# A change to a kernel

A Trainium2 kernel in Tile for eight cores. Each change is traced through the code before it is run; then its result is given, and at the end why.

## The inputs

From the reference program:

~~~python
D_MODEL = 1024
BATCH = 1
SEQ = 2048
DEPTH = 1
GRID_W = 64
CTX_LEN = 256
M_HEADS = 4
M_HEAD_DIM = D_MODEL // M_HEADS
M_WIDTH = M_HEADS * M_HEAD_DIM
P_GROUPS = 4
P_WIDTH = D_MODEL // 2
P_GROUP_DIM = P_WIDTH // P_GROUPS
POOL_WINDOWS = (2, 4, 8, 16)
CHUNK = 128
N_DIR = 2
N_GATE_COLS = N_DIR * 2 * M_HEADS
N_BRANCH = 2
IN_SIZES = (M_WIDTH, M_WIDTH, M_WIDTH, M_WIDTH, M_WIDTH, N_GATE_COLS, P_WIDTH, P_WIDTH, N_BRANCH * D_MODEL)
IN_WIDTH = sum(IN_SIZES)
EPS = 1e-6
M_INIT = -1e30
kernel_name = 'hybrid_mlstm_pool_flow_block'
_drawn_inputs = setup_float32
def setup_float32(seed: int = 0) -> dict:
    key = jax.random.key(0)
    ks = jax.random.split(key, 20)
    def nrm(k, shape, s):
        return jax.random.normal(k, shape, jnp.float32) * s
    i_b = nrm(ks[8], (DEPTH, N_DIR, 1, M_HEADS), 0.1)
    f_b = jnp.linspace(3.0, 6.0, M_HEADS, dtype=jnp.float32) + nrm(ks[9], (DEPTH, N_DIR, 1, M_HEADS), 0.1)
    return {
        'x': nrm(ks[0], (BATCH, SEQ, D_MODEL), 1.0),
        'c': nrm(ks[1], (BATCH, D_MODEL), 1.0),
        'ctx': nrm(ks[2], (BATCH, CTX_LEN, D_MODEL), 1.0),
        'c_ctx': nrm(ks[3], (D_MODEL,), 1.0),
        'norm_w': 1.0 + nrm(ks[4], (DEPTH, D_MODEL), 0.02),
        'ada_w': nrm(ks[5], (DEPTH, D_MODEL, 3 * D_MODEL), 0.5 * D_MODEL ** -0.5),
        'ada_b': nrm(ks[6], (DEPTH, 3 * D_MODEL), 0.01),
        'in_w': nrm(ks[7], (DEPTH, D_MODEL, IN_WIDTH), D_MODEL ** -0.5),
        'gate_b': jnp.concatenate([i_b, f_b], axis=2).reshape(DEPTH, N_GATE_COLS),
        'head_norm_w': 1.0 + nrm(ks[10], (DEPTH, M_WIDTH), 0.02),
        'pool_w': nrm(ks[11], (DEPTH, P_GROUPS, P_GROUP_DIM, P_GROUP_DIM), P_GROUP_DIM ** -0.5),
        'pool_scale': 1.0 + nrm(ks[12], (DEPTH, P_WIDTH), 0.1),
        'branch_m_w': nrm(ks[13], (DEPTH, M_WIDTH, D_MODEL), M_WIDTH ** -0.5),
        'branch_p_w': nrm(ks[14], (DEPTH, P_WIDTH, D_MODEL), P_WIDTH ** -0.5),
        'out_w': nrm(ks[15], (DEPTH, D_MODEL, D_MODEL), D_MODEL ** -0.5),
        'final_norm_w': 1.0 + nrm(ks[16], (D_MODEL,), 0.02),
    }
def setup_float32(seed=0):
    import zlib
    import numpy as np
    out = dict(_drawn_inputs(seed))
    spreads = {}
    factors = {'ctx': 22.337,
     'c_ctx': 39.923,
     'norm_w': 8.0,
     'ada_b': 8.0,
     'head_norm_w': 64.0,
     'pool_scale': 5.643,
     'final_norm_w': 8.224}
    for name, (base, spread) in spreads.items():
        noise = np.random.default_rng([zlib.crc32(name.encode()), seed]).standard_normal(out[name].shape)
        drawn = base * np.exp(spread * noise) if base else spread * noise
        out[name] = __import__('jax').numpy.asarray(drawn.astype(out[name].dtype))
    for name, factor in factors.items():
        out[name] = (out[name] * factor).astype(out[name].dtype)
    return out
def setup_inputs():
    return {k: jnp.asarray(v).astype(jnp.bfloat16) for k, v in setup_float32(0).items()}
~~~

## The kernel

This version passes the check below. Parts that the changes do not touch are left out, as marked.

~~~python
import numpy as np
import ml_dtypes
import concourse.bass as bass
import concourse.tile as tile
from concourse import mybir
from concourse.libnrt import PhysicalAddress, get_dma_mask_from_physical, logical_to_physical_core_id
from concourse.kernels.custom_comms.mesh import (
    tile_mesh_allgather_device,
    tile_mesh_alltoall_device,
)
F32 = mybir.dt.float32
BF = mybir.dt.bfloat16
HF = mybir.dt.float16
LOG512 = 9 * 0.6931471805599453
ACT = mybir.ActivationFunctionType
OP = mybir.AluOpType
CORES = ("core_a", "core_b", "hbm")
GROUPS = [list(range(8))]
POOL_W = (2, 4, 8, 16)
SHARED = dict(
    xr="xin", mg="xin", mT="xin", os="xs", xs="xs", m1="xs", junk="xin",
    ev="wa", to="wa", gz="wa", pm="xin", mx="wa", tz="wa", pw="wa", num="wa", hh="xs", y="xs", dg="wa", jk="junk",
)
BUFS = dict(xin=3, xs=3, wa=5, C=3, ss=6)
NEG = -1e30
EPS = 1e-6
def input_shard_spec():
    return {
        "ada_w": (None, None, CORES),
        "ada_b": (None, CORES),
    }
def _window(q, w, n):
    return max(q - w // 2, 0), min(q + w - w // 2, n)
def _pool_tables():
    col = np.zeros((8, 128, 2, 128), np.float32)
    cnt = np.zeros((8, 128, 16), np.float32)
    for r in range(8):
        s, w = r % 2, POOL_W[r // 2]
        def place(half, local):
            return local if half == 0 else 2047 - local
        for kind, half in ((0, s), (1, 1 - s)):
            for p in range(128):
                c = place(half, p) % 64
                r2 = p // 64 if kind == 0 else 1 - p // 64
                for c2 in range(64):
                    lo, hi = _window(place(s, c2) % 64, w, 64)
                    if lo <= c < hi:
                        col[r, p, kind, 64 * r2 + c2] = 1.0 / (hi - lo)
        for q in range(16):
            lo, hi = _window(place(s, 64 * q) // 64, w, 32)
            cnt[r, :, q] = 1.0 / (hi - lo)
    return col.reshape(8, 128, 256), cnt
def kernel(tc, ins, outs):
    nc = tc.nc
    V, S, G, T, SP = nc.vector, nc.scalar, nc.gpsimd, nc.tensor, nc.sync
    bf = ml_dtypes.bfloat16
    eye = np.eye(128, dtype=np.float32)
    rev = slice(None, None, -1)
    col_t, cnt_t = _pool_tables()
    table = np.zeros((8, 128, 656), np.float32)
    for r in range(8):
        half = [
            eye.astype(bf).view(np.uint16), eye[::-1].astype(bf).view(np.uint16), (-eye).astype(bf).view(np.uint16),
            eye.astype(np.float16).view(np.uint16), eye[::-1].astype(np.float16).view(np.uint16),
            (eye if r % 2 == 0 else eye[::-1]).astype(np.float16).view(np.uint16),
        ]
        packed = np.ascontiguousarray(np.concatenate(half, axis=1)).view(np.float32)
        table[r, :, 0:384] = packed
        table[r, :, 384:512] = eye
        table[r, :, 512:640] = np.ascontiguousarray(col_t[r].astype(bf)).view(np.float32)
        table[r, :, 640:656] = cnt_t[r]
    d_tab = nc.inline_tensor(np.ascontiguousarray(table.reshape(1024, 656).view(np.int32)), name="c_tab")
    x, ctx = ins["x"], ins["ctx"]
    in_w = ins["in_w"][0].rearrange("(k p) c -> p k c", p=128)
    vpid = V.partition_id()
    vs = V.snap(vpid % 2)
    vh = V.snap(vpid // 2)
    partner = V.snap(vh * 2 + (1 - vs))
    with (
        tc.sbuf_pool(name="per", bufs=1) as per,
        tc.sbuf_pool(name="wk", bufs=2) as wk,
        tc.tile_pool(name="dr", bufs=1, space=bass.MemoryType.DRAM) as dr,
# ... lines 83 to 88 left out
    ):
        def P(shape, dt, name, tag=None):
            return per.tile(shape, dt, name=name, tag=tag or name)
        def W_(shape, dt, name, bufs=2):
            tag = SHARED.get(name, name)
            return wk.tile(shape, dt, name=name, tag=tag, bufs=BUFS.get(tag, bufs))
        def MM(shape=(128, 512)):
            return pmm.tile(list(shape), F32, name="mm", tag="mm")
        def TR(dt=BF):
            return ptr.tile([128, 8, 128], dt, name="tr", tag="tr")
        def SM(shape, dt=F32):
            return psm.tile(list(shape), dt, name="sm", tag="sm")
        nhalf = P([128, 1], F32, "nhalf")
        V.memset(nhalf[:], -0.5)
        def rsqrt(t, eps):
            V.tensor_scalar(t[:], t[:], eps, None, OP.add)
            return G.tensor_tensor(t[:], t[:], nhalf[:], OP.pow)
        wrm = P([128, 512], BF, "wrm", tag="tz0")
        V.memset(wrm[:], 0.5)
        def keep_warm(n):
            m = MM()
            for i in range(n):
                T.matmul(m[:], wrm[:, 0:128], wrm[:], start=i == 0, stop=i == n - 1)
# ... lines 112 to 116 left out
        S.dma_start(out=vecs[0:8, :], in_=ins["c"][0, :].rearrange("(k p) -> k p", p=128))
        SP.dma_start(out=ada[:, 0:4, :], in_=ada_w[:, 0:4, :])
        S.dma_start(out=vecs[8:16, :], in_=ins["c_ctx"][:].rearrange("(k p) -> k p", p=128))
        warm = P([128, 1], F32, "warm")
        S.activation(warm[:], nhalf[:], ACT.Tanh)
        SP.dma_start(out=ada[:, 4:8, :], in_=ada_w[:, 4:8, :])
        pid = SP.partition_id()
        s_ = SP.snap(pid % 2)
        h_ = SP.snap(pid // 2)
        S.dma_start(out=vecs[16:19, :], in_=ins["ada_b"][0, :].rearrange("(k p) -> k p", p=128))
        S.dma_start(out=vecs[19:27, :], in_=ins["norm_w"][0, :].rearrange("(k p) -> k p", p=128))
        tab = P([128, 384], I32, "tab")
        SP.dma_start(out=tab[:, 0:64], in_=d_tab[bass.ds(pid * 128, 128), 0:64])
        cbv = tab[:, 0:192].bitcast(BF)
        ident, exch, negi = cbv[:, 0:128], cbv[:, 128:256], cbv[:, 256:384]
        chv = tab[:, 192:384].bitcast(HF)
        identh, exchh, perm = chv[:, 0:128], chv[:, 128:256], chv[:, 256:384]
        xT = P([128, 8, 1024], HF, "xT", tag="t16")
        cT = P([128, 8, 256], HF, "cT", tag="t4")
        fT = P([128, 8, 256], HF, "fT")
        xraw = P([128, 8, 1024], BF, "xraw", tag="cb16")
        wqp = P([128, 8, 528], BF, "wqp", tag="t8q")
        gbb = P([128, 16], BF, "gbb")
        wkv = P([128, 8, 512], BF, "wkv", tag="t8a")
        for i in range(8):
            SP.dma_start(out=xraw[:, i, :], in_=x[0, bass.ds(s_ * (1920 - 256 * i) + 128 * i, 128), :])
            if i == 3:
                SP.dma_start(out=tab[:, 64:384], in_=d_tab[bass.ds(pid * 128, 128), 64:384])
                SP.dma_start(out=gbb[:], in_=ins["gate_b"][0, :].partition_broadcast(128))
                SP.dma_start(out=wqp[:, :, 384:400], in_=in_w[:, :, 5120:5136])
                SP.dma_start(out=wqp[:, :, 256:384], in_=in_w[:, :, bass.ds(h_ * 128 + 5136, 128)])
                SP.dma_start(out=wkv[:, :, 0:256], in_=in_w[:, :, bass.ds(h_ * 256 + 1024, 256)])
                SP.dma_start(out=wkv[:, :, 256:512], in_=in_w[:, :, bass.ds(h_ * 256 + 2048, 256)])
        vec2 = P([3, 128], BF, "vec2")
        SP.dma_start(out=vec2[0:2, :], in_=ins["head_norm_w"][0, bass.ds(h_ * 256, 256)].rearrange("(k p) -> k p", p=128))
        SP.dma_start(out=vec2[2:3, :], in_=ins["pool_scale"][0:1, bass.ds(h_ * 128, 128)])
        th = P([16, 128], F32, "th")
        S.activation(th[:], vecs[0:16, :], ACT.Tanh, scale=0.5)
        V.scalar_tensor_tensor(vecs[0:16, :], th[:], 1.0, vecs[0:16, :], OP.add, OP.mult)
        vps = SM([128, 16], BF)
        T.transpose(vps[:], vecs[0:16, :], ident[0:16, 0:16])
        sT = P([128, 16], BF, "sT")
        V.tensor_copy(sT[:], vps[:])
        vps = SM([128, 27], BF)
        T.transpose(vps[:], vecs[0:27, :], ident[0:27, 0:27])
        vT = P([128, 30], F32, "vT")
        V.tensor_copy(vT[:, 0:27], vps[:])
# ... lines 164 to 169 left out
        for b in range(3):
            V.tensor_scalar(mod[:, 2 * b : 2 * b + 2], mps[:, 2 * b : 2 * b + 2], 0.5, vT[:, 16 + b : 17 + b], OP.mult, OP.add)
        craw = P([128, 2, 1024], BF, "craw", tag="t8n")
        mall = P([128, 8, 6], F32, "mall")
        tile_mesh_allgather_device(tc, mall[:], mod[:], "R p f -> S p R f", replica_groups=GROUPS)
        mv = mall[:].rearrange("p r f -> p (r f)").rearrange("p (b v) -> p b v", v=2)
        for j in range(2):
            SP.dma_start(out=craw[:, j, :], in_=ctx[0, bass.ds(s_ * (128 - 256 * j) + 128 * j, 128), :])
        tabf = P([128, 272], I32, "tabf")
        SP.dma_start(out=tabf[:], in_=d_tab[bass.ds(pid * 128, 128), 384:656])
        eyef = tabf[:, 0:128].bitcast(F32)
        colf = tabf[:, 128:256].bitcast(BF)
        rcnt = tabf[:, 256:272].bitcast(F32)
        SP.dma_start(out=wqp[:, :, 0:256], in_=in_w[:, :, bass.ds(h_ * 256, 256)])
        xfin = []
        for i in range(2):
            t = P([128, 1024], BF, f"xf{i}")
            SP.dma_start(out=t[:], in_=x[0, bass.ds(pid * 128 if i == 0 else 1920 - pid * 128, 128), :])
            xfin.append(t)
        SP.dma_start(out=wqp[:, :, 400:528], in_=in_w[:, :, bass.ds(h_ * 128 + 5648, 128)])
        woz = P([128, 8, 512], BF, "woz", tag="t8w")
        SP.dma_start(out=woz[:, :, 0:256], in_=in_w[:, :, bass.ds(h_ * 256 + 3072, 256)])
        SP.dma_start(out=woz[:, :, 256:512], in_=in_w[:, :, bass.ds(h_ * 256 + 4096, 256)])
        plw = P([128, 128], BF, "plw")
        SP.dma_start(out=plw[:], in_=ins["pool_w"][0].rearrange("g c d -> (g c) d")[bass.ds(h_ * 128, 128), :])
        last_pow = [None]
        def nt_pair(name):
            return P([128, 2], F32, name)
        def nt_square(src, ss, on_act):
            junk = W_([128, 1024], BF, "junk")
            if on_act:
                S.activation(junk[:], src, ACT.Square, accum_out=ss)
            else:
                V.scalar_tensor_tensor(junk[:], src, 1.0, src, OP.mult, OP.mult, accum_out=ss)
        def nt_root(ss):
            if last_pow[0] is None:
                G.tensor_scalar(ss[:], ss[:], 1024 * EPS, None, OP.add)
            else:
                with tc.issue_after(last_pow[0].ins):
                    G.tensor_scalar(ss[:], ss[:], 1024 * EPS, None, OP.add)
            last_pow[0] = G.tensor_tensor(ss[:], ss[:], nhalf[:].to_broadcast([128, 2]), OP.pow)
        def nt_mul(src, ss):
            xs = W_([128, 1024], HF, "xs")
            V.tensor_scalar(xs[:], src, ss, 32.0, OP.mult, OP.mult)
            return xs
        def nt_scale(src, ss, pm, mm=False, xs=None):
            xs = nt_mul(src, ss) if xs is None else xs
            tp = pmm.tile([128, 8, 128], HF, name="mm", tag="mm") if mm else TR(HF)
            for k in range(8):
                T.transpose(tp[:, k, :], xs[:, k * 128 : k * 128 + 128], pm)
            return tp
        def nt_out(tp, dst, i, on_act):
            (S.copy if on_act else V.tensor_copy)(dst[:, :, i * 128 : i * 128 + 128], tp[:])
        jobs = [(xraw[:, i, :], xT, i) for i in range(8)] + [(craw[:, j, :], cT, j) for j in range(2)]
        ssp = [nt_pair(f"ssp{n}") for n in range(6)]
        tps = {}
        aff = P([128, 2, 8], F32, "aff")
        def affine(dst, v, sl, split):
            for k in range(8):
                o = dst[:, k, sl]
                if split and k >= 6 and dst is xT:
                    G.tensor_scalar(o, o, aff[:, v, k : k + 1], mv[:, k, v : v + 1], OP.mult, OP.add)
                elif split and k >= 5:
                    S.activation(o, o, ACT.Identity, scale=aff[:, v, k : k + 1], bias=mv[:, k, v : v + 1])
                else:
                    V.tensor_scalar(o, o, aff[:, v, k : k + 1], mv[:, k, v : v + 1], OP.mult, OP.add)
        kv = P([128, 10, 514], HF, "kv", tag="kv")
        V.memset(kv[:, :, 512:513], 1.0 / 32)
        gall = P([128, 10, 16], F32, "gall")
        gsel = P([128, 4, 10], F32, "gsel")
        psb = P([128, 12, 128], BF, "psb")
        def lhs(t, k):
            return xT[:, k, t * 128 : t * 128 + 128] if t < 8 else cT[:, k, (t - 8) * 128 : (t - 8) * 128 + 128]
        def mm_gp(t):
            g = MM([128, 144])
            n0 = 0 if t < 8 else 128
            for k in range(8):
                T.matmul(g[:, n0:144], lhs(t, k), wqp[:, k, 256 + n0 : 400], start=k == 0, stop=k == 7)
            return g
        def ev_gp(t, g):
            V.tensor_tensor(gall[:, t, :], g[:, 128:144], gbb[:], OP.add)
            if t < 8:
                S.copy(psb[:, t, :], g[:, 0:128])
        def proj_gp(t):
            ev_gp(t, mm_gp(t))
        def mm_kv(t):
            m = MM()
            for k in range(8):
                T.matmul(m[:], lhs(t, k), wkv[:, k, :], start=k == 0, stop=k == 7)
            return m
        def ev_kv(t, m):
            S.copy(kv[:, t, 0:256], m[:, 0:256])
            V.tensor_scalar(kv[:, t, 256:512], m[:, 256:512], 1.0 / 32, None, OP.mult)
        def proj_kv(t):
            ev_kv(t, mm_kv(t))
        Pl = P([128, 5, 32, 64], HF, "Pl", tag="t20")
        G.memset(Pl[:, 0, 0:8, :], 0.0)
        def pool_cols(b):
            m = MM()
            for j in range(4):
                i = 4 * b + j
                kind = i // 8
                T.matmul(m[:, j * 128 : j * 128 + 128], psb[:, i if i < 8 else 19 - i, :], colf[:, kind * 128 : kind * 128 + 128], start=True, stop=True)
            S.copy(Pl[:, 0, 8 + 8 * b : 16 + 8 * b, :].rearrange("p a b -> p (a b)"), m[:])
        mix = {}
        def pool_mean():
            t = W_([128, 16, 64], HF, "xs")
            V.tensor_tensor(
                t[:], Pl[:, bass.ds(V.snap(vh + 1), 1), bass.ds(V.snap(vs + 8), 16), :].rearrange("p o a b -> p (o a) b"),
                rcnt.unsqueeze(2).to_broadcast([128, 16, 64]), OP.mult,
            )
            mix["mean"] = t
        def pool_mix():
            tp = TR()
            for i in range(8):
                T.transpose(tp[:, i, :], psb[:, i, :], ident)
            mx = W_([128, 1024], BF, "xs")
            V.tensor_tensor(mx[:], mix["mean"][:].rearrange("p a b -> p (a b)"), tp[:].rearrange("p a b -> p (a b)"), OP.subtract)
            mix["mx"] = mx
        qT = P([128, 2, 1024], HF, "qT")
        kT = P([128, 2, 1024], HF, "kT")
        def proj_q(j, n):
            m = MM()
            for k in range(8):
                T.matmul(m[:], wqp[:, k, j * 128 : j * 128 + 128], xT[:, k, n * 512 : n * 512 + 512], start=k == 0, stop=k == 7)
            S.mul(qT[:, j, n * 512 : n * 512 + 512], m[:], 1.0 / 256)
        def trans_k(n):
            tp = TR(HF)
            for c in range(4):
                for j in range(2):
                    T.transpose(tp[:, j * 4 + c, :], kv[:, 4 * n + c, j * 128 : j * 128 + 128], identh)
            V.tensor_copy(kT[:, :, n * 512 : n * 512 + 512], tp[:].rearrange("p (j c) t -> p j (c t)", j=2))
        Gt = P([128, 8, 256], BF, "Gt")
        late = []
        def flush():
            while late:
                late.pop(0)()
        def proj_oz(t):
            m = MM()
            for k in range(8):
                T.matmul(m[:], lhs(t, k), woz[:, k, :], start=k == 0, stop=k == 7)
            to = W_([128, 512], BF, "to")
            S.activation(to[:], m[:], ACT.Tanh, scale=0.5)
            def gate():
                gz = W_([128, 256], F32, "gz")
                V.scalar_tensor_tensor(gz[:], to[:, 0:256], 1.0, m[:, 256:512], OP.add, OP.mult)
                V.scalar_tensor_tensor(Gt[:, t, :], to[:, 256:512], 1.0, gz[:], OP.add, OP.mult)
            late.append(gate)
        tzs = [P([128, 512], BF, f"tz{b}") for b in range(2)]
        def proj_zp(blk):
            z = MM()
            for k in range(8):
                T.matmul(z[:], wqp[:, k, 400:528], xT[:, k, blk * 512 : blk * 512 + 512], start=k == 0, stop=k == 7)
            tz = W_([128, 512], BF, "to")
            S.activation(tz[:], z[:], ACT.Tanh, scale=0.5)
            late.append(lambda: V.scalar_tensor_tensor(tzs[blk][:], tz[:], 1.0, z[:], OP.add, OP.mult))
        tga = None
        def proj_g(*parts):
            m = MM()
            o = 0
            for hf, i, a, b in parts:
                dst = m[:, o : o + b - a]
                for k in range(8):
                    w = wgA[a // 512][:, k, a % 512 : a % 512 + b - a] if hf == 0 else wgBt[:, k, a:b]
                    T.matmul(dst, fT[:, k, i * 128 : i * 128 + 128], w, start=k == 0, stop=k == 7)
                late.append(lambda dst=dst, c=hf * 1024 + a, i=i: S.activation(tga[:, i, c : c + dst.shape[-1]], dst, ACT.Tanh, scale=0.5))
                o += b - a
        def sq(i, on_act=True):
            nt_square(jobs[i][0], ssp[i // 2][:, i % 2 : i % 2 + 1], on_act)
        def xs_mul(i):
            return nt_mul(jobs[i][0], ssp[i // 2][:, i % 2 : i % 2 + 1])
        def xs(i, scaled=None):
            pm = perm if i < 10 else identh if i == 10 else exchh
            tps[i] = nt_scale(jobs[i][0], ssp[i // 2][:, i % 2 : i % 2 + 1], pm, i in (1, 3, 5, 7), scaled)
        def xo(i, on_act):
            nt_out(tps.pop(i), jobs[i][1], jobs[i][2], on_act)
        jobs += [(xfin[i][:], fT, i) for i in range(2)]
        sq(0)
        sq(1, False)
        nt_root(ssp[0])
        sq(2)
        sq(3)
        nt_root(ssp[1])
        for i in range(4):
            xs(i)
        keep_warm(4)
        xo(0, True)
        xo(1, False)
        for v in range(2):
            V.scalar_tensor_tensor(aff[:, v, :], mv[:, 8:16, v], 1.0, vT[:, 19:27], OP.add, OP.mult)
        xo(2, True)
        tp = tps.pop(3)
        S.copy(xT[:, 5:8, 384:512], tp[:, 5:8, :])
        affine(xT, 0, slice(0, 256), True)
        V.tensor_copy(xT[:, 0:5, 384:512], tp[:, 0:5, :])
        g = [mm_gp(t) for t in range(2)]
        affine(xT, 0, slice(256, 512), True)
        g += [mm_gp(t) for t in range(2, 4)]
        sq(4)
        sq(5, False)
        nt_root(ssp[2])
        sq(6)
        sq(7)
# ... lines 373 to 400 left out
        for t in range(4, 8):
            ev_gp(t, g[t - 4])
        gps = SM([8, 128])
        T.transpose(gps[:], mv[:, 16:24, 0], eyef)
        m4 = mm_kv(4)
        xo(8, False)
        xo(9, True)
        grow = P([8, 128], BF, "grow", tag="th")
        V.tensor_scalar(grow[:], gps[:], 0.5, None, OP.mult)
        dG = dr.tile([8, 128], BF, name="dG")
        SP.dma_start(out=dG[:], in_=grow[:])
        affine(cT, 1, slice(0, 256), True)
        vps = SM([128, 3], BF)
        T.transpose(vps[:], vec2[:], ident[0:3, 0:3])
        m5 = mm_kv(5)
        ev_kv(4, m4)
        V.tensor_copy(vT[:, 27:30], vps[:])
        hn4 = P([128, 3], F32, "hn4")
        V.tensor_scalar(hn4[:, 0:2], vT[:, 27:29], 4.0, None, OP.mult)
        V.tensor_scalar(hn4[:, 2:3], vT[:, 29:30], 0.5, None, OP.mult)
        def own_p():
            V.tensor_copy(psb[:, 8:12, :].rearrange("p a b -> p (a b)"), pr[:, bass.ds(partner, 1), :])
        pr = P([128, 8, 512], BF, "pr", tag="t8p")
        tile_mesh_allgather_device(tc, pr[:], psb[:, 4:8, :].rearrange("p a b -> p (a b)"), "R p f -> S p R f", replica_groups=GROUPS)
        for t in (8, 9):
            proj_gp(t)
        m6 = mm_kv(6)
        for q, off in enumerate((vs * 8 + vh, vs * 8 + vh + 4, vh + 8 - vs * 8, vh + 12 - vs * 8)):
            V.tensor_copy(gsel[:, q, :], gall[:, :, bass.ds(V.snap(off), 1)])
        ev_kv(5, m5)
        ev_kv(6, m6)
        gr = SM([10, 4, 128])
        for q in range(4):
            T.transpose(gr[:, q, :], gsel[:, q, :], eyef)
        rows = P([10, 4, 128], F32, "rows")
        V.tensor_copy(rows[:], gr[:])
        fpre = rows[:, 1:4:2, :]
        lf = P([10, 2, 128], F32, "lf")
        V.scalar_tensor_tensor(lf[:], fpre, -1.0, fpre, OP.mult, OP.max)
        S.activation(lf[:], lf[:], ACT.Exp, scale=-1.0)
        S.activation(lf[:], lf[:], ACT.Ln, bias=1.0)
        wgA = [P([128, 8, 512], BF, f"wgA{n}", tag=f"t8w{n}") for n in range(2)]
        for n in range(2):
            SP.dma_start(out=wgA[n][:], in_=in_w[:, :, 6160 + 512 * n : 6672 + 512 * n])
        fnw = P([128, 1024], BF, "fnw")
        SP.dma_start(out=fnw[:], in_=ins["final_norm_w"][:].partition_broadcast(128))
        proj_kv(8)
        own_p()
        pool_cols(0)
        m9 = mm_kv(9)
        m7 = mm_kv(7)
        V.scalar_tensor_tensor(lf[:], fpre, 0.0, lf[:], OP.min, OP.subtract)
        zero = P([10, 128], F32, "zero", tag="th")
        V.memset(zero[:], 0.0)
        b_ = P([10, 2, 128], F32, "b_")
        a_ = P([10, 2, 128], F32, "a_")
        cm = P([10, 2, 128], F32, "cm")
        V.tensor_tensor_scan(b_[:, 0, :], lf[:, 0, :], zero[:], 0.0, OP.add, OP.add)
        V.tensor_tensor_scan(b_[:, 1, rev], lf[:, 1, rev], zero[:], 0.0, OP.add, OP.add)
        V.tensor_tensor(a_[:], rows[:, 0:4:2, :], b_[:], OP.subtract)
        V.tensor_tensor_scan(cm[:, 0, :], a_[:, 0, :], a_[:, 0, :], NEG, OP.max, OP.max)
        V.tensor_tensor_scan(cm[:, 1, rev], a_[:, 1, rev], a_[:, 1, rev], NEG, OP.max, OP.max)
        ev_kv(9, m9)
        ev_kv(7, m7)
        er = SM([1, 4, 10])
        for q, col in enumerate((cm[:, 0, 127:128], b_[:, 0, 127:128], cm[:, 1, 0:1], b_[:, 1, 0:1])):
            T.transpose(er[:, q, :], col, eyef[0:10, 0:10])
        ends = P([1, 4, 10], F32, "ends")
        V.tensor_copy(ends[:], er[:])
        mn = P([1, 2, 10], F32, "mn")
        mp = P([1, 2, 10], F32, "mp")
        V.memset(mn[:], 0.0)
        V.memset(mp[:], NEG)
        V.tensor_tensor_scan(mn[:, 0, 8:10], ends[:, 0, 8:10], ends[:, 1, 8:10], NEG, OP.max, OP.add)
        V.tensor_tensor_scan(mn[:, 0, 0:8], ends[:, 0, 0:8], ends[:, 1, 0:8], mn[:, 0, 9:10], OP.max, OP.add)
        msend = P([1, 8], F32, "msend")
        V.tensor_copy(msend[:], mn[:, 0, 0:8])
        mrecv = P([1, 8, 8], F32, "mrecv")
        tile_mesh_allgather_device(tc, mrecv[:], msend[:], "R p f -> S p R f", replica_groups=GROUPS)
        V.tensor_copy(mp[:, 0, 9:10], mn[:, 0, 8:9])
        V.tensor_copy(mp[:, 0, 0:1], mn[:, 0, 9:10])
        V.tensor_copy(mp[:, 0, 1:8], mn[:, 0, 0:7])
        ones1 = P([1, 128], F32, "ones1")
        V.memset(ones1[:], 1.0)
        dcr = P([1, 2, 10], F32, "dcr")
        dec = P([1, 2, 10], F32, "dec")
        mcol = P([10, 2, 2], F32, "mcol")
        decb = P([128, 2, 10], F32, "decb")
        tri = P([10, 2, 3, 128], F32, "tri")
        qc = P([128, 2, 3, 10], F32, "qc")
        negM = P([10, 2, 128], F32, "negM")
        wrow = P([10, 2, 128], HF, "wrow")
        nbc = P([128, 2, 1024], F32, "nbc", tag="t8n")
        wbc = P([128, 2, 1024], HF, "wbc", tag="t4")
        dM = dr.tile([2, 8, 128], F32, name="dM")
        dW = dr.tile([2, 8, 128], HF, name="dW")
        def gate_rows_1(d):
            V.tensor_tensor(dcr[:, d, :], ends[:, 2 * d + 1, :], mn[:, d, :], OP.subtract)
            V.tensor_tensor(dec[:, d, :], dcr[:, d, :], mp[:, d, :], OP.add)
            S.activation(dec[:, d, :], dec[:, d, :], ACT.Exp)
        def gate_rows_2(d):
            n = 10 - 2 * d
            cps = SM([128, 16])
            T.matmul(cps[0:10, 0:1], mp[:, d, :], eyef[0:1, 0:1], start=True, stop=True)
            T.matmul(cps[0:10, 1:2], dcr[:, d, :], eyef[0:1, 0:1], start=True, stop=True)
            T.matmul(cps[:, 2:12], ones1[:], dec[:, d, :], start=True, stop=True)
            V.tensor_copy(mcol[:, d, :], cps[0:10, 0:2])
            V.tensor_copy(decb[:, d, :], cps[:, 2:12])
            V.tensor_scalar(negM[0:n, d, :], cm[0:n, d, :], mcol[0:n, d, 0:1], -1.0, OP.max, OP.mult)
            S.activation(tri[0:n, d, 2, :], a_[0:n, d, :], ACT.Exp, bias=mcol[0:n, d, 1:2])
            SP.dma_start(out=dM[d], in_=negM[0:8, d, :])
            S.activation(wrow[0:n, d, :], negM[0:n, d, :], ACT.Exp, bias=mcol[0:n, d, 0:1])
            SP.dma_start(out=dW[d], in_=wrow[0:8, d, :])
            SP.dma_start(out=nbc[:, d, :], in_=dM[d].rearrange("a b -> (a b)").partition_broadcast(128))
            SP.dma_start(out=wbc[:, d, :], in_=dW[d].rearrange("a b -> (a b)").partition_broadcast(128))
            V.tensor_tensor(tri[0:n, d, 1, :], negM[0:n, d, :], b_[0:n, d, :], OP.subtract)
            V.tensor_scalar(tri[0:n, d, 1, :], tri[0:n, d, 1, :], LOG512, 80.0, OP.subtract, OP.min)
            S.activation(tri[0:n, d, 1, :], tri[0:n, d, 1, :], ACT.Exp)
            V.tensor_copy(tri[0:n, d, 0, :], a_[0:n, d, :])
        def gate_rows_3(d):
            n = 10 - 2 * d
            qps = SM([128, 3, 10])
            for q in (2, 0, 1):
                T.transpose(qps[:, q, 0:n], tri[0:n, d, q, :], eyef[0:n, 0:n])
            V.tensor_copy(qc[:, d, :, 0:n], qps[:, :, 0:n])
        Wt = P([128, 8, 2, 128], HF, "Wt")
        def intra_mask(d):
            sgn = 1 if d == 0 else -1
            G.affine_select(
                nbc[:, d, :].rearrange("p (c t) -> p c t", c=8), nbc[:, d, :].rearrange("p (c t) -> p c t", c=8),
                pattern=[[0, 8], [sgn, 128]], compare_op=OP.is_ge, fill=NEG, base=0, channel_multiplier=-sgn,
            )
        def intra_weights(d, cs):
            for c in cs:
                S.activation(Wt[:, c, d, :], nbc[:, d, c * 128 : c * 128 + 128], ACT.Exp, bias=qc[:, d, 0, c : c + 1])
        def outer_rhs(d, c):
            ev = W_([128, 257], HF, "ev")
            V.tensor_scalar(ev[:], kv[:, c, 256:513], qc[:, d, 2, c : c + 1], None, OP.mult)
            return ev
        def outer(d, c, ev):
            us = []
            for j in range(2):
                u = MM([128, 257])
                T.matmul(u[:], kv[:, c, j * 128 : j * 128 + 128], ev[:], start=True, stop=True)
                us.append(u)
            return us
        def advance(d, c, old, us):
            new = W_([128, 2, 257], F32, "C")
            for j in range(2):
                if old is None:
                    V.tensor_copy(new[:, j, :], us[j][:])
                else:
                    V.scalar_tensor_tensor(new[:, j, :], old[:, j, :], decb[:, d, c : c + 1], us[j][:], OP.mult, OP.add)
            return new
        gate_rows_1(0)
        proj_q(0, 0)
        pool_cols(1)
        sq(10)
        sq(11)
        nt_root(ssp[5])
        gate_rows_2(0)
        pool_cols(2)
        intra_mask(0)
        proj_q(1, 0)
        proj_q(0, 1)
        gate_rows_3(0)
        levels = [(1, 1, 1, 31), (2, 2, 2, 29), (3, 4, 4, 25), (4, 8, 8, 17)]
        with tc.issue_after(last_pow[0].ins):
            for lv, step, base, n in levels:
                a = base // 2 if lv > 1 else 0
                last_sum = G.tensor_tensor(Pl[:, lv, base : base + n, :], Pl[:, lv - 1, a : a + n, :], Pl[:, lv - 1, a + step : a + step + n, :], OP.add)
        Cball = P([128, 2, 8, 2, 257], HF, "Cball", tag="cb16")
        def b_rows():
            V.tensor_copy(mp[:, 1, 7:8], mrecv[:, bass.ds(partner, 1), 7])
            V.tensor_tensor_scan(mn[:, 1, 7::-1], ends[:, 2, 7::-1], ends[:, 3, 7::-1], mp[:, 1, 7:8], OP.max, OP.add)
            V.tensor_copy(mp[:, 1, 0:7], mn[:, 1, 1:8])
            gate_rows_1(1)
        qTw = P([128, 2, 2, 1024], HF, "qTw", tag="t8w")
        def q_weighted(d):
            V.tensor_tensor(qTw[:, d, :, :], qT[:], wbc[:, d, :].unsqueeze(1).to_broadcast([128, 2, 1024]), OP.mult)
        def final_affine():
            with tc.issue_after(last_sum.ins):
                for k in range(8):
                    G.tensor_scalar(fT[:, k, :], fT[:, k, :], aff[:, 0, k : k + 1], mv[:, k, 0:1], OP.mult, OP.add)
        order = [8, 9] + list(range(8))
        after = {
            0: [lambda: proj_zp(0)],
            1: [lambda: xs(10, sc[0]), lambda: xs(11, sc[1]), lambda: proj_zp(1)],
            2: [lambda: xo(10, False), lambda: xo(11, True), final_affine, lambda: proj_oz(0)],
            3: [b_rows, lambda: proj_oz(1), lambda: trans_k(0)],
            4: [lambda: proj_oz(2), lambda: gate_rows_2(1)],
            5: [lambda: intra_mask(1), lambda: proj_oz(3), lambda: trans_k(1)],
            6: [lambda: proj_oz(4), lambda: gate_rows_3(1), pool_mean],
            7: [lambda: proj_oz(5), pool_mix],
            8: [lambda: proj_oz(6)],
            9: [],
        }
        st = None
        evs = [outer_rhs(0, 8), outer_rhs(0, 9)]
        sc = [xs_mul(10), xs_mul(11)]
        proj_q(1, 1)
        for n, c in enumerate(order):
            us = outer(0, c, evs.pop(0))
            st = advance(0, c, st, us)
            if n < 8:
                evs.append(outer_rhs(0, order[n + 2]))
            flush()
            if n >= 1 and n < 9:
                S.copy(Cball[:, 0, order[n + 1], :, :], st[:])
            if n >= 3:
                intra_weights(0, [n - 3])
# ... lines 612 to 614 left out
        def load_ow(n):
            SP.dma_start(out=ow[:, 4 * n : 4 * n + 4, :], in_=ins["out_w"][0].rearrange("(k p) c -> p k c", p=128)[:, 4 * n : 4 * n + 4, :])
        Cw = P([128, 2, 257], HF, "Cw")
        V.tensor_copy(Cw[:], st[:])
        Cr = P([128, 8, 514], HF, "Cr", tag="t8a")
        tile_mesh_allgather_device(tc, Cr[:], Cw[:].rearrange("p a b -> p (a b)"), "R p f -> S p R f", replica_groups=GROUPS)
        load_ow(0)
        gbc = P([128, 1024], BF, "gbc", tag="psb")
        SP.dma_start(out=gbc[:], in_=dG[:].rearrange("a b -> (a b)").partition_broadcast(128))
# ... lines 624 to 626 left out
        def pool_out(blk):
            y = MM()
            T.matmul(y[:], plw[:], mix["mx"][:, 512 * blk : 512 * blk + 512], start=True, stop=True)
            V.scalar_tensor_tensor(
                sendp[:, 4 * blk : 4 * blk + 4, :].rearrange("p a b -> p (a b)"), y[:], hn4[:, 2:3], tzs[blk][:], OP.mult, OP.mult
            )
# ... lines 633 to 643 left out
        def load_gB(n):
            SP.dma_start(out=wgBt[:, :, 512 * n : 512 * n + 512], in_=in_w[:, :, 7184 + 512 * n : 7696 + 512 * n])
# ... lines 646 to 648 left out
        def scores(c):
            tk = slice(c * 128, c * 128 + 128)
            sp = SM([128, 128])
            for j in range(2):
                T.matmul(sp[:], kT[:, j, tk], qT[:, j, tk], start=j == 0, stop=j == 1)
            return sp
        def weigh(c, sp):
            pw = W_([128, 2, 128], HF, "pw")
            V.tensor_tensor(pw[:], Wt[:, c, :, :], sp[:].unsqueeze(1).to_broadcast([128, 2, 128]), OP.mult)
            return pw
        def numer(c, pw):
            tk = slice(c * 128, c * 128 + 128)
            num = []
            for d in range(2):
                m = MM([128, 257])
                for j in range(2):
                    T.matmul(m[:], qTw[:, d, j, tk], Cball[:, d, c, j, :], start=j == 0, stop=False)
                T.matmul(m[:], pw[:, d, :], kv[:, c, 256:513], start=False, stop=True)
                num.append(m)
            return num
        def absolute(num):
            den = W_([128, 2], F32, "den")
            for d in range(2):
                S.activation(den[:, d : d + 1], num[d][:, 256:257], ACT.Abs)
            return den
        def denom(c, num, den):
            V.tensor_tensor(den[:], den[:], qc[:, :, 1, c], OP.max)
            V.reciprocal(den[:], den[:])
            hh = W_([128, 257], F32, "hh")
            G.memset(hh[:, 256:257], (256 * EPS) ** 0.5)
            S.activation(hh[:, 0:256], num[0][:, 0:256], ACT.Copy, scale=den[:, 0:1])
            return hh
        def combine(num, den, hh):
            V.scalar_tensor_tensor(hh[:, 0:256], num[1][:, 0:256], den[:, 1:2], hh[:, 0:256], OP.mult, OP.add)
            jk = W_([128, 257], BF, "jk")
            sq = W_([128, 1], F32, "sq")
            S.activation(jk[:], hh[:], ACT.Square, accum_out=sq[:])
            return sq
        def gate_y(c, hh, sq):
            y = W_([128, 256], BF, "y")
            V.scalar_tensor_tensor(y[:], hh[:, 0:256], sq[:], Gt[:, c, :], OP.mult, OP.mult)
            return y
        def trans_y(y):
            tp = TR()
            for j in range(2):
                T.transpose(tp[:, j, :], y[:, j * 128 : j * 128 + 128], ident)
            return tp
        def out_y(c, tp):
            for j in range(2):
                S.mul(send[:, c, j * 128 : j * 128 + 128], tp[:, j, :], hn4[:, j : j + 1])
# ... lines 699 to 701 left out
        def load_late():
            load_ow(1)
            t = P([128, 4, 1024], BF, "bp", tag="t8a")
            SP.dma_start(out=t[:], in_=ins["branch_p_w"][0].rearrange("(k p) c -> p k c", p=128))
            bpw.append(t)
        def scale_ow_pool(k, n):
            o = ow[:, k, n * 512 : n * 512 + 512]
            G.tensor_tensor(o, o, gbc[:, n * 512 : n * 512 + 512], OP.mult)
        def scale_ow(k):
            V.tensor_tensor(ow[:, k, :], ow[:, k, :], gbc[:], OP.mult)
        def load_bm():
            for n in range(2):
                t = P([128, 4, 1024], BF, f"bm{n}", tag=f"t8w{n}")
                SP.dma_start(out=t[:], in_=ins["branch_m_w"][0].rearrange("(k p) c -> p k c", p=128)[:, 4 * n : 4 * n + 4, :])
                bmw.append(t)
        def f_bp(i, n):
            cs = slice(n * 512, n * 512 + 512)
            yp = MM()
            for h in range(4):
                T.matmul(yp[:], recvp[:, 2 * h + i, :], bpw[0][:, h, cs], start=h == 0, stop=h == 3)
            late.append(
                lambda: V.scalar_tensor_tensor(mgs[i][:, cs], tga[:, i, 1024 + n * 512 : 1536 + n * 512], 1.0, yp[:], OP.add, OP.mult)
            )
# ... lines 725 to 791 left out
        S.activation(warm[:], warm[:], ACT.Sqrt, scale=0.0)
        def branch_m(i, n, mid=None):
            cs = slice(n * 512, n * 512 + 512)
            ym = MM()
            for h in range(4):
                if h == 3 and mid:
                    mid()
                for j in range(2):
                    T.matmul(ym[:], recv[:, 2 * h + i, j * 128 : j * 128 + 128], bmw[h // 2][:, 2 * (h % 2) + j, cs], start=h + j == 0, stop=h + j == 4)
            m1 = W_([128, 512], BF, "m1")
            V.scalar_tensor_tensor(m1[:], tga[:, i, n * 512 : n * 512 + 512], 1.0, ym[:], OP.add, OP.mult)
            V.tensor_tensor(mgs[i][:, cs], mgs[i][:, cs], m1[:], OP.add)
        oall = [P([128, 2, 8, 512], BF, "oall0", tag="cb16"), P([128, 2, 8, 512], BF, "oall1", tag="t16")]
        def merged_T(i, n, mT):
            tp = TR()
            for k in range(4):
                c = 512 * n + 128 * k
                T.transpose(tp[:, k, :], mgs[i][:, c : c + 128], ident if i == 0 else exch)
            S.copy(mT[:, 4 * n : 4 * n + 4, :], tp[:, 0:4, :])
        def chip_mask(chip, src, dst):
            a, b = (PhysicalAddress.from_phys(logical_to_physical_core_id(chip[0] + r, chip[1], trn_type="TRN2")) for r in (src, dst))
            return a, b, get_dma_mask_from_physical(a.phys, b.phys)
        def slot(i, r):
            return r if i == 0 else 7 - r
# ... lines 816 to 835 left out
        def store_own(i, n):
            out, cs = outs[0][0], slice(n * 512, n * 512 + 512)
            with tc.If(pid == 0):
                SP.dma_start(out=out[0:128, cs] if i == 0 else out[1920:2048, cs], in_=own[i, n][:])
        def store(i, n):
            out, cs = outs[0][0], slice(n * 512, n * 512 + 512)
            with tc.If(pid == 0):
                rows_ = out[128:1024, cs] if i == 0 else out[1024:1920, cs]
                SP.dma_start(out=rows_.rearrange("(r p) c -> p r c", p=128), in_=oall[i][:, n, 1 - i : 8 - i])
        def project(i, m, q, mT, half):
            a, b = pieces[i][q]
            for k in range(4 * half, 4 * half + 4):
                T.matmul(m[q], mT[:, k, :], ow[:, k, a:b], start=False, stop=k == 7)
        def square(i, m, q):
            junk = W_([128, 512], BF, "jk")
            S.activation(junk[:, 0 : m[q].shape[-1]], m[q], ACT.Square, accum_out=s2[i][:, q : q + 1])
        def partial(i):
            if len(pieces[i]) == 2:
                V.tensor_scalar(s2[i][:, 0:1], s2[i][:, 0:1], 1024 * EPS, None, OP.add)
            else:
                V.tensor_scalar(s2[i][:, 0:1], s2[i][:, 0:1], s2[i][:, 1:2], 1024 * EPS, OP.add, OP.add)
        def finish(i, ss, weighted, m):
            q = len(pieces[i])
            S.activation(ss[:, q - 1 : q], ss[:, q - 1 : q], ACT.Sqrt, bias=ss[:, 0:1])
            own[f"root{i}"] = V.reciprocal(ss[:, 0:1], ss[:, q - 1 : q])
            os_ = [P([128, 512], BF, f"os{i}{n}", tag=("tz0", "tz1", "lf", "negM")[2 * i + n]) for n in range(2)]
            if q == 3:
                V.scalar_tensor_tensor(os_[1][:, 256:512], m[2], ss[:, 0:1], fnw[:, 768:1024], OP.mult, OP.mult)
                S.mul(os_[1][:, 0:256], weighted[1][:, 0:256], ss[:, 0:1])
                V.tensor_scalar(os_[0][:, 0:256], weighted[0][:, 0:256], ss[:, 0:1], None, OP.mult)
                S.mul(os_[0][:, 256:512], weighted[0][:, 256:512], ss[:, 0:1])
            else:
                V.tensor_scalar(os_[0][:], weighted[0][:], ss[:, 0:1], None, OP.mult)
                S.mul(os_[1][:], weighted[1][:], ss[:, 0:1])
            for n in range(2):
                own[i, n] = os_[n]
            with tc.issue_after(root.ins if i == 0 else own["root0"].ins):
                deliver(i)
        own = {}
        pieces = [[(0, 512), (512, 1024)], [(0, 512), (512, 768), (768, 1024)]]
        s2 = [W_([128, 3], F32, "ss2") for i in range(2)]
        for i in range(2):
            mT = W_([128, 8, 128], BF, "mT")
            branch_m(i, 0)
            branch_m(i, 1, lambda: merged_T(i, 0, mT))
            m = []
            for a, b in pieces[i]:
                m.append(MM([128, b - a])[:])
                T.matmul(m[-1], ident, xfin[i][:, a:b], start=True, stop=False)
            project(i, m, 0, mT, 0)
            merged_T(i, 1, mT)
            for q in range(1, len(m)):
                project(i, m, q, mT, 0)
            weighted = [W_([128, 512], F32, "pm") for n in range(2)]
            for q, (a, b) in enumerate(pieces[i]):
                project(i, m, q, mT, 1)
                square(i, m, q)
                if q == len(m) - 2:
# ... lines 894 to 903 left out
~~~

## The check

Each version is built for the chip and then run in the instruction-level simulator with its race detector on. The run must end, and the outputs must be finite and agree with the reference within bounds. A version can fail by a data race, a semaphore race, a deadlock, NaN or inf, wrong values, a read of memory that it has not written, or a refusal by the build. The simulator fills memory that was never written with NaN and refuses most reads of bytes that still belong to an earlier tile. Tile gives a tile its slot at its first write; tiles of one tag take their slots in the order in which the code first writes them, while other ready work may be reordered; a deadlock over slots is found when the kernel is built.

## Change 1, to the kernel above

~~~diff
--- before.py
+++ after.py
@@ -61,7 +61,8 @@
     for r in range(8):
         half = [
             eye.astype(bf).view(np.uint16), eye[::-1].astype(bf).view(np.uint16), (-eye).astype(bf).view(np.uint16),
-            eye.astype(np.float16).view(np.uint16), eye[::-1].astype(np.float16).view(np.uint16),
+            eye.astype(np.float16).view(np.uint16),
+            (eye[::-1] if r % 2 == 0 else eye).astype(np.float16).view(np.uint16),
             (eye if r % 2 == 0 else eye[::-1]).astype(np.float16).view(np.uint16),
         ]
         packed = np.ascontiguousarray(np.concatenate(half, axis=1)).view(np.float32)
@@ -130,7 +131,7 @@
         cbv = tab[:, 0:192].bitcast(BF)
         ident, exch, negi = cbv[:, 0:128], cbv[:, 128:256], cbv[:, 256:384]
         chv = tab[:, 192:384].bitcast(HF)
-        identh, exchh, perm = chv[:, 0:128], chv[:, 128:256], chv[:, 256:384]
+        identh, perm2, perm = chv[:, 0:128], chv[:, 128:256], chv[:, 256:384]
         xT = P([128, 8, 1024], HF, "xT", tag="t16")
         cT = P([128, 8, 256], HF, "cT", tag="t4")
         fT = P([128, 8, 256], HF, "fT")
@@ -181,11 +182,9 @@
         colf = tabf[:, 128:256].bitcast(BF)
         rcnt = tabf[:, 256:272].bitcast(F32)
         SP.dma_start(out=wqp[:, :, 0:256], in_=in_w[:, :, bass.ds(h_ * 256, 256)])
-        xfin = []
+        xfin = P([128, 2, 1024], BF, "xfin")
         for i in range(2):
-            t = P([128, 1024], BF, f"xf{i}")
-            SP.dma_start(out=t[:], in_=x[0, bass.ds(pid * 128 if i == 0 else 1920 - pid * 128, 128), :])
-            xfin.append(t)
+            SP.dma_start(out=xfin[:, i, :], in_=x[0, bass.ds(pid * 128 if i == 0 else 1920 - pid * 128, 128), :])
         SP.dma_start(out=wqp[:, :, 400:528], in_=in_w[:, :, bass.ds(h_ * 128 + 5648, 128)])
         woz = P([128, 8, 512], BF, "woz", tag="t8w")
         SP.dma_start(out=woz[:, :, 0:256], in_=in_w[:, :, bass.ds(h_ * 256 + 3072, 256)])
@@ -202,12 +201,13 @@
             else:
                 V.scalar_tensor_tensor(junk[:], src, 1.0, src, OP.mult, OP.mult, accum_out=ss)
         def nt_root(ss):
+            n = ss.shape[-1]
             if last_pow[0] is None:
                 G.tensor_scalar(ss[:], ss[:], 1024 * EPS, None, OP.add)
             else:
                 with tc.issue_after(last_pow[0].ins):
                     G.tensor_scalar(ss[:], ss[:], 1024 * EPS, None, OP.add)
-            last_pow[0] = G.tensor_tensor(ss[:], ss[:], nhalf[:].to_broadcast([128, 2]), OP.pow)
+            last_pow[0] = G.tensor_tensor(ss[:], ss[:], nhalf[:].to_broadcast([128, n]), OP.pow)
         def nt_mul(src, ss):
             xs = W_([128, 1024], HF, "xs")
             V.tensor_scalar(xs[:], src, ss, 32.0, OP.mult, OP.mult)
@@ -221,7 +221,7 @@
         def nt_out(tp, dst, i, on_act):
             (S.copy if on_act else V.tensor_copy)(dst[:, :, i * 128 : i * 128 + 128], tp[:])
         jobs = [(xraw[:, i, :], xT, i) for i in range(8)] + [(craw[:, j, :], cT, j) for j in range(2)]
-        ssp = [nt_pair(f"ssp{n}") for n in range(6)]
+        ssp = [nt_pair(f"ssp{n}") for n in range(5)] + [P([128, 1], F32, "ssp5")]
         tps = {}
         aff = P([128, 2, 8], F32, "aff")
         def affine(dst, v, sl, split):
@@ -234,7 +234,7 @@
                 else:
                     V.tensor_scalar(o, o, aff[:, v, k : k + 1], mv[:, k, v : v + 1], OP.mult, OP.add)
         kv = P([128, 10, 514], HF, "kv", tag="kv")
-        V.memset(kv[:, :, 512:513], 1.0 / 32)
+        V.memset(kv[:, :, 512:514], 1.0 / 32)
         gall = P([128, 10, 16], F32, "gall")
         gsel = P([128, 4, 10], F32, "gsel")
         psb = P([128, 12, 128], BF, "psb")
@@ -336,14 +336,15 @@
                 o += b - a
         def sq(i, on_act=True):
             nt_square(jobs[i][0], ssp[i // 2][:, i % 2 : i % 2 + 1], on_act)
-        def xs_mul(i):
-            return nt_mul(jobs[i][0], ssp[i // 2][:, i % 2 : i % 2 + 1])
         def xs(i, scaled=None):
-            pm = perm if i < 10 else identh if i == 10 else exchh
-            tps[i] = nt_scale(jobs[i][0], ssp[i // 2][:, i % 2 : i % 2 + 1], pm, i in (1, 3, 5, 7), scaled)
+            tps[i] = nt_scale(jobs[i][0], ssp[i // 2][:, i % 2 : i % 2 + 1], perm, i in (1, 3, 5, 7), scaled)
         def xo(i, on_act):
             nt_out(tps.pop(i), jobs[i][1], jobs[i][2], on_act)
-        jobs += [(xfin[i][:], fT, i) for i in range(2)]
+        apid = S.partition_id()
+        aother = S.snap(1 - apid % 2)
+        vother = V.snap(1 - vs)
+        gpid = G.partition_id()
+        gother = G.snap((1 - gpid % 2) * 128)
         sq(0)
         sq(1, False)
         nt_root(ssp[0])
@@ -424,11 +425,14 @@
         tile_mesh_allgather_device(tc, pr[:], psb[:, 4:8, :].rearrange("p a b -> p (a b)"), "R p f -> S p R f", replica_groups=GROUPS)
         for t in (8, 9):
             proj_gp(t)
-        m6 = mm_kv(6)
+        m8 = mm_kv(8)
+        own_p()
         for q, off in enumerate((vs * 8 + vh, vs * 8 + vh + 4, vh + 8 - vs * 8, vh + 12 - vs * 8)):
             V.tensor_copy(gsel[:, q, :], gall[:, :, bass.ds(V.snap(off), 1)])
         ev_kv(5, m5)
-        ev_kv(6, m6)
+        ev_kv(8, m8)
+        kvr = P([128, 8, 514], HF, "kvr", tag="t8p")
+        tile_mesh_allgather_device(tc, kvr[:], kv[:, 8, :], "R p f -> S p R f", replica_groups=GROUPS, stream="ctx")
         gr = SM([10, 4, 128])
         for q in range(4):
             T.transpose(gr[:, q, :], gsel[:, q, :], eyef)
@@ -444,10 +448,8 @@
             SP.dma_start(out=wgA[n][:], in_=in_w[:, :, 6160 + 512 * n : 6672 + 512 * n])
         fnw = P([128, 1024], BF, "fnw")
         SP.dma_start(out=fnw[:], in_=ins["final_norm_w"][:].partition_broadcast(128))
-        proj_kv(8)
-        own_p()
+        m6 = mm_kv(6)
         pool_cols(0)
-        m9 = mm_kv(9)
         m7 = mm_kv(7)
         V.scalar_tensor_tensor(lf[:], fpre, 0.0, lf[:], OP.min, OP.subtract)
         zero = P([10, 128], F32, "zero", tag="th")
@@ -460,7 +462,7 @@
         V.tensor_tensor(a_[:], rows[:, 0:4:2, :], b_[:], OP.subtract)
         V.tensor_tensor_scan(cm[:, 0, :], a_[:, 0, :], a_[:, 0, :], NEG, OP.max, OP.max)
         V.tensor_tensor_scan(cm[:, 1, rev], a_[:, 1, rev], a_[:, 1, rev], NEG, OP.max, OP.max)
-        ev_kv(9, m9)
+        ev_kv(6, m6)
         ev_kv(7, m7)
         er = SM([1, 4, 10])
         for q, col in enumerate((cm[:, 0, 127:128], b_[:, 0, 127:128], cm[:, 1, 0:1], b_[:, 1, 0:1])):
@@ -488,6 +490,7 @@
         decb = P([128, 2, 10], F32, "decb")
         tri = P([10, 2, 3, 128], F32, "tri")
         qc = P([128, 2, 3, 10], F32, "qc")
+        turned = P([10, 128], F32, "turned")
         negM = P([10, 2, 128], F32, "negM")
         wrow = P([10, 2, 128], HF, "wrow")
         nbc = P([128, 2, 1024], F32, "nbc", tag="t8n")
@@ -508,6 +511,8 @@
             V.tensor_copy(decb[:, d, :], cps[:, 2:12])
             V.tensor_scalar(negM[0:n, d, :], cm[0:n, d, :], mcol[0:n, d, 0:1], -1.0, OP.max, OP.mult)
             S.activation(tri[0:n, d, 2, :], a_[0:n, d, :], ACT.Exp, bias=mcol[0:n, d, 1:2])
+            if d == 0:
+                S.activation(turned[:], a_[:, 0, rev], ACT.Exp, bias=mcol[:, 0, 1:2])
             SP.dma_start(out=dM[d], in_=negM[0:8, d, :])
             S.activation(wrow[0:n, d, :], negM[0:n, d, :], ACT.Exp, bias=mcol[0:n, d, 0:1])
             SP.dma_start(out=dW[d], in_=wrow[0:8, d, :])
@@ -519,10 +524,14 @@
             V.tensor_copy(tri[0:n, d, 0, :], a_[0:n, d, :])
         def gate_rows_3(d):
             n = 10 - 2 * d
-            qps = SM([128, 3, 10])
+            qps = SM([128, 4, 10])
             for q in (2, 0, 1):
                 T.transpose(qps[:, q, 0:n], tri[0:n, d, q, :], eyef[0:n, 0:n])
-            V.tensor_copy(qc[:, d, :, 0:n], qps[:, :, 0:n])
+            if d == 0:
+                T.transpose(qps[:, 3, :], turned[:], eyef[0:10, 0:10])
+            V.tensor_copy(qc[:, d, :, 0:n], qps[:, 0:3, 0:n])
+            if d == 0:
+                V.tensor_copy(qc[:, 0, 2, 9:10], qps[:, 3, 9:10])
         Wt = P([128, 8, 2, 128], HF, "Wt")
         def intra_mask(d):
             sgn = 1 if d == 0 else -1
@@ -555,8 +564,7 @@
         gate_rows_1(0)
         proj_q(0, 0)
         pool_cols(1)
-        sq(10)
-        sq(11)
+        nt_square(xfin[:, bass.ds(aother, 1), :].rearrange("p o c -> p (o c)"), ssp[5][:, 0:1], True)
         nt_root(ssp[5])
         gate_rows_2(0)
         pool_cols(2)
@@ -578,15 +586,23 @@
         qTw = P([128, 2, 2, 1024], HF, "qTw", tag="t8w")
         def q_weighted(d):
             V.tensor_tensor(qTw[:, d, :, :], qT[:], wbc[:, d, :].unsqueeze(1).to_broadcast([128, 2, 1024]), OP.mult)
-        def final_affine():
+        other = {}
+        def final_scale():
+            other["xs"] = nt_mul(xfin[:, bass.ds(vother, 1), :].rearrange("p o c -> p (o c)"), ssp[5][:, 0:1])
+        def final_transpose():
+            other["tp"] = nt_scale(None, None, perm2, xs=other["xs"])
+        def final_tiles():
+            t = W_([128, 8, 128], HF, "xs")
+            S.copy(t[:], other["tp"][:])
+            V.tensor_copy(fT[:, :, bass.ds(V.snap(vs * 128), 128)], xT[:, :, bass.ds(V.snap(vpid * 128), 128)])
             with tc.issue_after(last_sum.ins):
                 for k in range(8):
-                    G.tensor_scalar(fT[:, k, :], fT[:, k, :], aff[:, 0, k : k + 1], mv[:, k, 0:1], OP.mult, OP.add)
+                    G.tensor_scalar(fT[:, k, bass.ds(gother, 128)], t[:, k, :], aff[:, 0, k : k + 1], mv[:, k, 0:1], OP.mult, OP.add)
         order = [8, 9] + list(range(8))
         after = {
             0: [lambda: proj_zp(0)],
-            1: [lambda: xs(10, sc[0]), lambda: xs(11, sc[1]), lambda: proj_zp(1)],
-            2: [lambda: xo(10, False), lambda: xo(11, True), final_affine, lambda: proj_oz(0)],
+            1: [final_transpose, lambda: proj_zp(1)],
+            2: [final_tiles, lambda: proj_oz(0)],
             3: [b_rows, lambda: proj_oz(1), lambda: trans_k(0)],
             4: [lambda: proj_oz(2), lambda: gate_rows_2(1)],
             5: [lambda: intra_mask(1), lambda: proj_oz(3), lambda: trans_k(1)],
@@ -596,8 +612,10 @@
             9: [],
         }
         st = None
-        evs = [outer_rhs(0, 8), outer_rhs(0, 9)]
-        sc = [xs_mul(10), xs_mul(11)]
+        evs = [outer_rhs(0, 8)]
+        V.tensor_copy(kv[:, 9, :], kvr[:, bass.ds(partner, 1), :].rearrange("p o c -> p (o c)"))
+        evs.append(outer_rhs(0, 9))
+        final_scale()
         proj_q(1, 1)
         for n, c in enumerate(order):
             us = outer(0, c, evs.pop(0))
@@ -881,7 +899,7 @@
             m = []
             for a, b in pieces[i]:
                 m.append(MM([128, b - a])[:])
-                T.matmul(m[-1], ident, xfin[i][:, a:b], start=True, stop=False)
+                T.matmul(m[-1], ident, xfin[:, i, a:b], start=True, stop=False)
             project(i, m, 0, mT, 0)
             merged_T(i, 1, mT)
             for q in range(1, len(m)):
~~~

### Trace

1. Hunks in order.
   - Table packing: the fifth 128-column fp16 block of `table` becomes parity dependent.
   - `exchh` is renamed `perm2`, same columns of `chv`.
   - `xfin` becomes one tile [128, 2, 1024] BF instead of two.
   - `nt_root` takes its width from `ss.shape[-1]`.
   - `ssp[5]` becomes [128, 1].
   - The `kv` memset covers columns 512 and 513.
   - `xs_mul` and jobs 10 and 11 go; register values `aother`, `vother`, `gother` come.
   - Tile 8 of `kv` is projected earlier, `own_p` moves up, `kvr` (tag `t8p`) is gathered on `stream="ctx"`, and tile 9 is no longer projected.
   - `turned` [10, 128] F32 and a fourth column group of `qps` feed `qc[:, 0, 2, 9]`.
   - One square replaces two.
   - `final_scale`, `final_transpose` and `final_tiles` replace the code that filled `fT`.
   - `kv[:, 9, :]` is copied out of `kvr`.
   - The residual matmul indexes `xfin[:, i, a:b]`.

2. Table. The six blocks remain 128 uint16 columns each, 768 in all, 384 words, so `table[r, :, 0:384] = packed` still fits. `d_tab[bass.ds(pid * 128, 128), ...]` loads each core's own block. Even r: `perm` is eye and `perm2` is reversed; odd r: the opposite. `exchh` has one printed reader, the old `xs`, which is rewritten. Printed code leaves no stale name.

3. Is the own half of `fT` the same data as before? Old slot 0 held x rows from `pid * 128`, natural order; old slot 1 held rows from `1920 - pid * 128`, reversed. `xraw` tile i starts at `s_ * (1920 - 256 * i) + 128 * i` and is transposed with `perm`. Core 0: tile 0, rows 0, natural, to offset `vs * 128` = 0. Core 3: tile 3 starts at 1920 - 768 + 384 = 1536 = 1920 - 3*128, reversed, to offset 128. Core 7: 1920 - 1792 + 896 = 1024 = 1920 - 896, offset 128. All match. `xT` carries the affine with `aff[:, 0, k]` and `mv[:, k, 0]`, which is the one `fT` received. The affine of tiles 4 to 7 is in left-out lines, but `proj_q(., 1)` already reads columns 512 to 1023 as finished data.

4. The other half. Core 0 needs `xfin[:, 1]` reversed at offset 128: `vother` = 1, `perm2` is reversed, `gother` = 128. Core 3 needs `xfin[:, 0]` natural at offset 0: `vother` = 0, `perm2` is eye, `gother` = 0. The square on ScalarE uses `aother`, the same parity. Correct on both parities; the two written ranges together cover all 256 columns.

5. Legality of `final_tiles`. GpSimd cannot touch PSUM, as the Trainium skill's PSUM page states; is `t` in SBUF? `S.copy(t[:], other["tp"][:])` puts it there through `W_`, and GpSimd reads `t`, `aff`, `mv` and writes `fT`, all SBUF. VectorE's `fT` copy and GpSimd's writes go to disjoint halves; if tracking treats register offsets as overlapping, it only adds a wait. Every operand is written first: `xT`, `tp` and `t`.

6. Slots of tag `xs` (3). Before: two scaled tiles, then `mean`, then `mx`. Now: `other["xs"]`, `t`, `mean`, `mx`. `mx` at n = 7 needs the slot of `other["xs"]`, whose last readers are the transposes issued at n = 1. `hh` and `y` later need the slot of `t`, freed by the eight GpSimd operations, which wait only on `last_sum`, issued earlier. No cycle. One `TR` tile is held from n = 1 to n = 2, where two were before.

7. Is the partner's tile 8 the own tile 9? `craw` starts at `s_ * (128 - 256 * j) + 128 * j`. s = 0: tile 8 is rows 0..127, tile 9 rows 128..255, natural. s = 1: tile 8 is rows 128..255, tile 9 rows 0..127, reversed. So on s = 0, partner tile 8 at partition p is row 255 - p, which is own tile 9 token 127 - p; s = 1 mirrors this. `partner = vh * 2 + (1 - vs)` keeps `h_`, so the weight columns agree. The content is tile 9 with tokens reversed.

8. Does the weighting follow that reversal? `outer_rhs(0, 9)` scales partition p by `qc[p, 0, 2, 9]`. `turned` is `exp(a_[:, 0, rev] + mcol[:, 0, 1:2])`; row 9 at p is token 127 - p. `T.transpose(qps[:, 3, :], turned[:], eyef[0:10, 0:10])` puts it in column 9, and `V.tensor_copy(qc[:, 0, 2, 9:10], qps[:, 3, 9:10])` overwrites the unreversed value after the wider copy, on the same engine. The outer product sums over tokens, so order is free if k, v and weight agree. Other readers of `kv[:, 9]`: `trans_k` uses 4n + c, at most 7; `numer` indexes own chunks; direction 1 has n = 8. The suspicion of a mismatch closes.

9. `turned` is written for all 10 rows from `a_` and `mcol`, both written on 10 rows for d = 0. The negative step is only an access-pattern step on the free dim; VectorE reads `a_` so already, and the Trainium skill does not list a ScalarE bar. `qps` grows to 128 * 4 * 10 F32, 160 bytes per partition, inside one bank; fp32 transposes there accumulate nothing.

10. `kvr` source: `kv[:, 8, :]` is 514 columns: 0..255 by `S.copy`, 256..511 by VectorE, 512..513 by the widened memset. Column 513 was unwritten before and would have been sent as NaN; `V.memset(kv[:, :, 512:514], 1.0 / 32)` closes it. The receive shape [128, 8, 514] HF is that of `Cr`, which the same collective fills.

11. Reuse of `t8p`. `pr` occupies it until `own_p`. In code order `own_p()` now precedes the first write of `kvr`; the second gather waits until `own_p()` has read `pr` and the slot is released, and the build sees no cycle, since `own_p()` needs nothing from `kvr`. Can a peer write `kvr` while this core still reads `pr`? Peers wait for a collective's ready signal, and Tile ties the slot to `own_p`. Size goes from 8192 to 8224 bytes; with `turned` 512 and `ssp5` the growth is small. Whether the helper accepts `stream` and how it keeps semaphores apart is not printed; no printed line shows a conflict.

12. PSUM order. Before the kvr gather: `m5`, two gate tiles, `m8`, then evacuation of 5 and 8, the same count as with `m6`. After: `m6`, pool, `m7`, with the pool copy issued before `ev_kv(6)` and `ev_kv(7)`; formerly `m8`, pool, `m9`, `m7`. Fewer tiles are held. Tiles 4 to 8 all get evacuated before their uses in `outer` and `trans_k`.

13. `kv[:, 9, :]` is copied from `kvr` before `evs.append(outer_rhs(0, 9))`, both on VectorE under Tile tracking; the gather does not depend on anything VectorE issues later on any core: its input is `ev_kv(8)`. No cross-core cycle.

14. `nt_root(ssp[5])`: n = 1, `nhalf[:].to_broadcast([128, 1])` matches; other pairs give n = 2. `xfin[:, i, a:b]` gives the same [128, b - a] moving operand, and both rows are loaded.

15. Weighing: every index, order and token reversal agrees with its producer. The riskiest access is the gather into `kvr` over the slot of `pr`, closed by its wait for `own_p()`; the residual doubt is the unseen stream handling. The forecast is a pass.

Verdict before the run: it passes the check (chance of passing: 77 in 100).

### Result

The version passed the check.

## Why change 1 passed

A near version read memory that it had not written, or went out of bounds:

~~~text
concourse.bass_interp.WorkerFailure: Worker process crashed during simulation: 4 (exit code 1)
Worker 4 raised RuntimeError: Attempt to read data for sbuf tensor kv_250 (id: 37) accessed memory that's partially uninitialized
~~~

From that version to this one:

~~~diff
--- before.py
+++ after.py
@@ -235,5 +235,5 @@
                     V.tensor_scalar(o, o, aff[:, v, k : k + 1], mv[:, k, v : v + 1], OP.mult, OP.add)
         kv = P([128, 10, 514], HF, "kv", tag="kv")
-        V.memset(kv[:, :, 512:513], 1.0 / 32)
+        V.memset(kv[:, :, 512:514], 1.0 / 32)
         gall = P([128, 10, 16], F32, "gall")
         gsel = P([128, 4, 10], F32, "gsel")
~~~

The change makes tile 8 of `kv` a collective's source: `tile_mesh_allgather_device(tc, kvr[:], kv[:, 8, :], ...)` sends all 514 columns. The printed writers cover 0 to 255 (`S.copy`), 256 to 511 (`V.tensor_scalar`) and the column set by the memset. In the kernel before the change the memset's slice ended at 513, so column 513 was never written; nothing read it there, since the printed users of `kv` take slices ending at 513 at most (`kv[:, c, 256:513]`).

The near version keeps `V.memset(kv[:, :, 512:513], 1.0 / 32)`, and its run stops on a read of `kv_250` that is "partially uninitialized". The two versions differ only in that memset, so column 513 is the unwritten part; the message does not name the reader, but the only printed read of that column is the gather's source, `kv[:, 8, :]`. With `512:514` every sent byte is written. The deciding rule is the checker's: it refuses most reads of unwritten memory, this one among them, as the message shows.

The values hold too: the partner's tile 8 is the own tile 9 with tokens reversed, and `turned`, built from `a_[:, 0, rev]`, reverses the weight written to `qc[:, 0, 2, 9:10]`.

The trace in hindsight. Step 10 decided it: it lists the written columns and closes 513 by the widened memset, the fault the near version shows. Its "would have been sent as NaN" is false: the near run refused the read as "partially uninitialized". Step 9's "160 bytes per partition" for `qps` is right: 4 * 10 * 4. Step 11's 8192 and 8224 bytes are right: 8 * 512 * 2 and 8 * 514 * 2; but that step counts `ssp5` as growth, and it shrinks from two F32 columns to one. Step 6's "wait only on `last_sum`" is too narrow: the eight GpSimd operations read `t`, so they also wait for its `S.copy`. Step 12's "Fewer tiles are held" is false: one tile fewer is written there, but in code order two still wait for evacuation together, `m6` and `m7` where `m9` and `m7` did before. Step 3 leaned on left-out lines for the affine of tiles 4 to 7, and step 11 left the `stream` argument open; the pass settles both for the simulator, not for a chip.

To carry over. When a change sends or copies a whole row of a buffer that was read only in slices, list the written columns and check that padding columns are among them.
